# A change to a kernel

A Trainium2 kernel in raw Bass for eight cores. Each change is traced through the code before it is run; then its result is given, and at the end why.

## The reference

~~~python
import jax, jax.numpy as jnp
from jax import lax
import numpy as np
D_MODEL = 1024
BATCH = 8
SEQ = 2048
DEPTH = 4
N_MIXERS = 2
EXPAND = 2
D_INNER = EXPAND * D_MODEL
CHUNK = 128
A_GROUPS = 8
CONV_W = 3
EPS = 1e-6
N_A = (DEPTH + 1) // 2
N_B = DEPTH // 2
kernel_name = "hybrid_gmlp_shortconv_trunk"
def rmsnorm(x, g):
    xf = x.astype(jnp.float32)
    y = xf * lax.rsqrt(jnp.mean(xf * xf, axis=-1, keepdims=True) + EPS)
    return (y * g.astype(jnp.float32)).astype(x.dtype)
def mixer_a(h, w_in, v_norm_g, w_s, b_s, w_out):
    b, s, _ = h.shape
    u, v, z = jnp.split(h @ w_in, 3, axis=-1)
    v = rmsnorm(v, v_norm_g)
    vc = v.reshape(b, s // CHUNK, CHUNK, A_GROUPS, D_INNER // A_GROUPS)
    causal = jnp.tril(jnp.ones((CHUNK, CHUNK), dtype=bool))
    ws = jnp.where(causal[None], w_s, jnp.zeros((), w_s.dtype))
    mixed = jnp.einsum("gts,bnsgc->bntgc", ws, vc)
    mixed = mixed + jnp.transpose(b_s)[None, None, :, :, None]
    mixed = mixed.reshape(b, s, D_INNER)
    y = u * mixed * jax.nn.silu(z)
    return y @ w_out
def mixer_b(h, w_in, w_conv, w_out):
    s = h.shape[1]
    bg, cg, xs, z = jnp.split(h @ w_in, 4, axis=-1)
    xc = cg * xs
    xp = jnp.pad(xc, ((0, 0), (CONV_W - 1, 0), (0, 0)))
    conv = w_conv[0] * xp[:, 0:s, :]
    for k in range(1, CONV_W):
        conv = conv + w_conv[k] * xp[:, k:k + s, :]
    y = bg * conv * jax.nn.silu(z)
    return y @ w_out
def setup_inputs(seed: int = 0) -> dict:
    key = jax.random.key(seed)
    ks = jax.random.split(key, 12)
    f32 = jnp.float32
    x = jax.random.normal(ks[0], (BATCH, SEQ, D_MODEL), f32)
    norm_g = 1.0 + 0.02 * jax.random.normal(ks[1], (DEPTH, D_MODEL), f32)
    final_g = 1.0 + 0.02 * jax.random.normal(ks[2], (D_MODEL,), f32)
    a_w_in = jax.random.normal(ks[3], (N_A, D_MODEL, 3 * D_INNER), f32) * D_MODEL ** -0.5
    a_v_norm_g = 1.0 + 0.02 * jax.random.normal(ks[4], (N_A, D_INNER), f32)
    a_w_s = jax.random.normal(ks[5], (N_A, A_GROUPS, CHUNK, CHUNK), f32) * CHUNK ** -0.5
    a_b_s = 1.0 + 0.1 * jax.random.normal(ks[6], (N_A, A_GROUPS, CHUNK), f32)
    a_w_out = jax.random.normal(ks[7], (N_A, D_INNER, D_MODEL), f32) * D_INNER ** -0.5
    b_w_in = jax.random.normal(ks[8], (N_B, D_MODEL, 4 * D_INNER), f32) * D_MODEL ** -0.5
    b_w_conv = jax.random.normal(ks[9], (N_B, CONV_W, D_INNER), f32) * CONV_W ** -0.5
    b_w_out = jax.random.normal(ks[10], (N_B, D_INNER, D_MODEL), f32) * D_INNER ** -0.5
    return {"x": x, "norm_g": norm_g, "final_g": final_g,
            "a_w_in": a_w_in, "a_v_norm_g": a_v_norm_g, "a_w_s": a_w_s, "a_b_s": a_b_s,
            "a_w_out": a_w_out, "b_w_in": b_w_in, "b_w_conv": b_w_conv, "b_w_out": b_w_out}
def reference(x, norm_g, final_g, a_w_in, a_v_norm_g, a_w_s, a_b_s, a_w_out,
              b_w_in, b_w_conv, b_w_out):
    for i in range(DEPTH):
        h = rmsnorm(x, norm_g[i])
        j = i // N_MIXERS
        if i % N_MIXERS == 0:
            x = x + mixer_a(h, a_w_in[j], a_v_norm_g[j], a_w_s[j], a_b_s[j], a_w_out[j])
        else:
            x = x + mixer_b(h, b_w_in[j], b_w_conv[j], b_w_out[j])
    return rmsnorm(x, final_g)
~~~

## The kernel

This version passes the check below. Parts that the changes do not touch are left out, as marked.

~~~python
import numpy as np
from contextlib import ExitStack
import concourse.bass as bass
import concourse.mybir as mybir
from concourse.bass_utils import run_bass_kernel_spmd
F32 = mybir.dt.float32
F32R = mybir.dt.float32r
BF16 = mybir.dt.bfloat16
AF = mybir.ActivationFunctionType
ALU = mybir.AluOpType
AX = mybir.AxisListType
D = 1024
DI = 2048
SEQ = 2048
T = 1024
TB = 512
NTB = T // TB
NTC = T // 128
PC = 256
NPC = SEQ // PC
KD = D // 128
KI = DI // 128
# ... lines 23 to 25 left out
C_GF = C_GN + 32
C_GV = C_GF + 8
C_WC = C_GV + 32
C_MK = C_WC + 96
NCST = C_MK + 128
NSLOT = 3
# ... lines 32 to 34 left out
N_TILES = 2 * TILES_A + 2 * TILES_B
STAGES = [(l, p) for l in range(4) for p in range(2)]
LAST = len(STAGES) - 1
# ... lines 38 to 43 stand in the diff
def layer_base(l):
    return sum(TILES_A if i % 2 == 0 else TILES_B for i in range(l))
class Count:
    def __init__(self):
        self.uses = [0] * 8
        self.bank = 0
        self.psum = {}
        self.tile = {}
        self.tile_end = {}
# ... lines 53 to 56 left out
        self.wsum = {}
        self.square = {}
        self.add = {}
        self.root = {}
        self.h = {}
        self.held = -1
        self.y = {}
        self.y_ops = 0
        self._walk()
    def take(self, name, bank=None):
        if bank is None:
            bank = self.bank
            if bank == self.held:
                bank = (bank + 1) % 8
            self.bank = (bank + 1) % 8
        self.uses[bank] += 1
        self.psum[name] = (bank, self.uses[bank])
    def load(self, name, slot=None):
        if slot is None:
            slot = self.next_slot
# ... lines 77 to 82 left out
    def weight_sums(self, *tile):
        for i in range(4):
            self.wsum[tile + (i,)] = len(self.wsum) + 1
    def norm(self, s, g0, k, last=False):
# ... lines 87 to 90 left out
    def _walk(self):
        for s, (l, p) in enumerate(STAGES):
# ... lines 93 to 121 left out
            if is_a(s):
                for nq in range(2 if s else 0):
# ... lines 124 to 127 left out
                    for t0 in (0, 2):
# ... lines 129 to 133 left out
                            self.square_v(s, nb, tc)
                        for tc in (p0 + 4, p1 + 4):
# ... lines 136 to 142 stand in the diff
                        self.take((s, part, "z", g), bank[0])
                    for i, (m, jj, tb) in enumerate(UZ_ORDER):
                        self.take((s, m, 2 * g + jj, tb), 4 + i % 4)
# ... lines 146 to 151 left out
                    self.tile_end[s, "uz", g] = (s, "m", 2 * g + 1, NTB - 1)
# ... lines 153 to 155 left out
            else:
                for j in range(KI):
                    self.weight_sums(s, "b", j)
                    self.load((s, "b", j))
                    for u in range(2):
                        for part, bank in (("a1", BA), ("a2", BA), ("e", BE), ("b1", BB), ("b2", BB), ("b3", BB), ("c", BC)):
                            self.take((s, part, u, j), bank[u])
                        if j == 0:
                            self.take((s, "root", u), BE[u])
                            self.root[s, u] = len(self.root) + 1
                    self.y[s, j] = self.y_ops = self.y_ops + 1
                    self.tile_end[s, "b", j] = (s, "b3", 1, j)
                self.bank = 0
            if s < LAST:
                for dp in range(4):
                    self.load((s, "o", dp), GSLOT if dp == 2 and is_a(s + 1) else None)
                    for dd in range(2):
                        for tb in range(NTB):
# ... lines 174 to 191 left out
def build_program():
# ... lines 193 to 195 left out
    cst_d = nc.dram_tensor("cst", [128, NCST], F32, kind="ExternalInput").ap()
    wsb_d = nc.dram_tensor("wsb", [2, 128, 2048], F32, kind="ExternalInput").ap()
    out_d = nc.dram_tensor("out", [128, NPC, KD, PC], F32, kind="ExternalOutput").ap()
    N = Count()
    es = ExitStack()
    with es:
# ... lines 202 to 204 left out
        def sem(name):
            return es.enter_context(nc.semaphore(name))
        x_sb = sb("x_sb", [128, KD, SEQ], F32)
        hT = sb("hT", [128, KD, T], BF16)
        y_sb = sb("y_sb", [128, KI, T], BF16)
        side = sb("side", [128, 16384], BF16)
        wslot = [sb(f"wslot{i}", [128, 4096], BF16) for i in range(NSLOT)]
        cst = sb("cst_sb", [128, NCST], F32)
        wsb = sb("wsb_sb", [128, 2048], F32)
        eps_t = sb("eps_t", [128, 1], F32)
        sq = [sb(f"sq{i}", [128, TB], F32) for i in range(2)]
# ... lines 216 to 221 left out
        ssvs = sb("ssvs", [128, NTC], F32)
        rstdv = sb("rstdv", [128, NTC], F32)
        rstdt = sb("rstdt", [128, NTC], F32)
        gx = sb("gx", [128, 2 * T + 2], F32)
        xcb = gx[:, 0:T + 2]
        wsTs = [xcb[:, i * TB:(i + 1) * TB].bitcast(BF16).rearrange("p (a c) -> p a c", a=NTC) for i in range(2)]
# ... lines 228 to 233 stand in the diff
        sz = tsz + [conv[:, i * TB:(i + 1) * TB] for i in range(2)]
        junk = [conv[:, i * TB:i * TB + TB // 2].bitcast(BF16) for i in range(2)]
        halo = sb("halo", [128, 2, KI, 2], F32)
        banks = [es.enter_context(nc.psum_tensor(f"bank{i}", [128, 512], F32)) for i in range(8)]
        wextra = side[:, 0:4096]
        wsum = [side[:, i * 4096:(i + 1) * 4096] for i in range(2)]
        vsum = [side[:, i * 2048:(i + 1) * 2048].rearrange("p (k c) -> p k c", k=4) for i in range(4)]
        hsum = [side[:, 8192 + i * 2048:8192 + (i + 1) * 2048].rearrange("p (k t) -> p k t", k=4) for i in range(4)]
        hq = [[hT[:, 4 * i:4 * i + 4, tb * TB:(tb + 1) * TB] for tb in range(2)] for i in range(2)]
# ... lines 243 to 245 left out
        full = [sem(f"full{b}") for b in range(8)]
        emptied = [sem(f"emptied{b}") for b in range(8)]
        x_in = [sem(f"x_in{q}") for q in range(NPC)]
        cst_in = sem("cst_in")
        wsb_in = sem("wsb_in")
        w_in = [[sem(f"w_in{i}_{h}") for h in range(2)] for i in range(NSLOT + 2)]
# ... lines 252 to 261 left out
        ssv_done = sem("ssv_done")
        ssvs_done = sem("ssvs_done")
        vln_done = sem("vln_done")
        vroot_done = sem("vroot_done")
        masked = sem("masked")
        wb_done = sem("wb_done")
        y_done = sem("y_done")
# ... lines 269 to 274 stand in the diff
        wsum_vec = sem("wsum_vec")
        tap1_done = sem("tap1_done")
        conv_done = sem("conv_done")
        last_square = sem("last_square")
        last_sum = sem("last_sum")
        last_gain = sem("last_gain")
        out_done = sem("out_done")
        stored = sem("stored")
        def a_count(s):
            return sum(is_a(i) for i in range(s))
# ... lines 285 to 288 left out
        def b_halos(s):
            return 1 + sum(1 for i in range(s) if not is_a(i) and STAGES[i][1] == 0) * KI
        def quarters(tile):
# ... lines 292 to 297 stand in the diff
            W = tile.rearrange("p (k c) -> p k c", k=KD)
            return W[:, 0:4, :], W[:, 4:8, :]
        def sqv(q):
            return sq_ring[:, q * 2048:(q + 1) * 2048].rearrange("p (k t) -> p k t", k=KD)
        def tensor_program(e):
            def bank_for(name):
                b, n = N.psum[name]
                if n > 1:
                    e.wait_ge(emptied[b], n - 1)
                return b
            def wait_emptied(name):
                b, n = N.psum[name]
                e.wait_ge(emptied[b], n)
            def wait_tile(name):
                slot, n, _ = N.tile[name]
# ... lines 313 to 351 left out
            def make_root(name, sx, g0, n):
                b = bank_for(name)
                e.wait_ge(sum_done, N.add[sx, g0, KD - 1])
                a, c = (g0 // TB) % 2, g0 % TB
                e.matmul(banks[b][:, 0:n], lhsT=ones_f[:, :].bitcast(F32R), rhs=acc[a][:, c:c + n].bitcast(F32R), start=True, stop=True).then_inc(full[b], 1)
# ... lines 357 to 389 left out
            for s, (l, p) in enumerate(STAGES):
                o = 1 - p
                if is_a(s):
# ... lines 393 to 401 left out
                    else:
                        e.wait_ge(h_done, N.h[s, 1, KD - 1])
                        e.wait_ge(hsum_done, 4 * s + 4)
                        for nq in range(2):
# ... lines 406 to 412 left out
                            def m1(tc):
                                bank_for((s, "a1", "v", nq, tc))
                                product("a1", tc, hq[0][0], A11, True)
                            def m5(tc):
                                bank_for((s, "e", "v", nq, tc))
                                e.wait_ge(wsum_vec, N.wsum[s, "v", nq, 0])
                                product("e", tc, hsum[0], vsum[0], True)
                            def m6(tc):
                                wait_emptied((s, "a1", "v", nq, tc))
                                e.wait_ge(wsum_vec, N.wsum[s, "v", nq, 1])
                                product("b1", tc, hsum[1], vsum[1], False)
                            def m2(tc):
                                product("a2", tc, hq[1][0], A12, False)
                            def m7(tc):
                                wait_emptied((s, "b1", "v", nq, tc))
                                e.wait_ge(wsum_vec, N.wsum[s, "v", nq, 2])
                                product("b2", tc, hsum[2], vsum[2], False)
                            def m3(tc):
                                e.wait_ge(wsum_vec, N.wsum[s, "v", nq, 3])
                                product("c", tc, hq[1][1], vsum[3], False)
                            def m4(tc):
                                wait_emptied((s, "b2", "v", nq, tc))
                                product("b3", tc, hsum[3], A22, False)
                            for t0 in (0, 2):
# ... lines 437 to 449 left out
                                m4(t0 + 1)
                    if s == 0:
                        e.wait_ge(hsum_done, 4)
# ... lines 453 to 458 stand in the diff
                            b, _ = N.psum[s, part, "z", g]
                            for k in range(4):
                                i = e.matmul(banks[b][:, :], lhsT=left[:, k, :], rhs=right[:, k, :], start=(fresh and k == 0), stop=(k == 3), skip_group_check=True)
                            i.then_inc(full[b], 1)
                        def u_group(jj, tb):
                            b = bank_for((s, "u", 2 * g + jj, tb))
# ... lines 465 to 477 stand in the diff
                        e.wait_ge(wsum_vec, N.wsum[s, "z", g, 0])
                        product("e", S[:, 0], hsum[0], True)
                        u_group(0, 0)
                        wait_emptied((s, "a1", "z", g))
                        e.wait_ge(wsum_vec, N.wsum[s, "z", g, 2])
# ... lines 483 to 491 stand in the diff
                        product("b2", S[:, 2], hsum[2], False)
                        e.wait_ge(wsum_vec, N.wsum[s, "z", g, 3])
# ... lines 494 to 496 left out
                        wait_emptied((s, "b2", "z", g))
                        product("b3", Z22, hsum[3], False)
# ... lines 499 to 505 stand in the diff
                    e.wait_ge(hsum_done, 4 * s + 4)
                    for j in range(KI):
                        W = quarters(wait_tile((s, "b", j)))
                        S = quarters(wsum[j % 2])
                        def product(name, u, left, right, fresh):
                            b, _ = N.psum[s, name, u, j]
                            for k in range(4):
                                i = e.matmul(banks[b][:, :], lhsT=left[:, u, k, :], rhs=right[:, k, :], start=(fresh and k == 0), stop=(k == 3), skip_group_check=True)
                            i.then_inc(full[b], 1)
                        def m1(u):
                            bank_for((s, "a1", u, j))
                            product("a1", u, W[:, Q11], hq[0][0], True)
                        def m5(u):
                            bank_for((s, "e", u, j))
                            e.wait_ge(wsum_vec, N.wsum[s, "b", j, 0])
                            product("e", u, S[:, 0], hsum[0], True)
                        def m6(u):
                            wait_emptied((s, "a1", u, j))
                            e.wait_ge(wsum_vec, N.wsum[s, "b", j, 1])
                            product("b1", u, S[:, 1], hsum[1], False)
                        def m2(u):
                            product("a2", u, W[:, Q12], hq[1][0], False)
                        def m7(u):
                            wait_emptied((s, "b1", u, j))
                            e.wait_ge(wsum_vec, N.wsum[s, "b", j, 2])
                            product("b2", u, S[:, 2], hsum[2], False)
                        def m3(u):
                            e.wait_ge(wsum_vec, N.wsum[s, "b", j, 3])
                            product("c", u, S[:, 3], hq[1][1], False)
                        def m4(u):
                            wait_emptied((s, "b2", u, j))
                            product("b3", u, W[:, Q22], hsum[3], False)
# ... lines 538 to 612 left out
        def scalar_program(e):
            def wait_full(name):
                b, n = N.psum[name]
                e.wait_ge(full[b], n)
                return b
            def wait_emptied(name):
                b, n = N.psum[name]
                e.wait_ge(emptied[b], n)
# ... lines 621 to 626 left out
            def make_root(name, g0, n):
                root_from(name, rstd[:, g0 % T:g0 % T + n], n)
# ... lines 629 to 682 left out
            for s, (l, p) in enumerate(STAGES):
                o = 1 - p
                if is_a(s):
# ... lines 686 to 690 left out
                    for nq in range(2 if s else 0):
                        n0, n1 = 2 * nq, 2 * nq + 1
                        def seed(tc):
                            a = wait_full((s, "a1", "v", nq, tc))
                            b, n = N.psum[s, "b1", "v", nq, tc]
                            e.wait_ge(emptied[b], n - 1)
                            e.activation(out=banks[b][:, :], in_=banks[a][:, :], func=AF.Copy).then_inc(emptied[a], 1)
                        def fifth(tc, before):
                            b = wait_full((s, "e", "v", nq, tc))
                            if before:
                                e.wait_ge(copied_v, N.copied[(s,) + before])
                            e.activation(out=tm[tc % 2][:, :], in_=banks[b][:, :], func=AF.Copy).then_inc(emptied[b], 1)
# ... lines 703 to 706 left out
                        for t0 in (0, 2):
# ... lines 708 to 717 left out
                            wait_emptied((s, "b2", "v", nq, t1))
                            square_v(s, n1, t1 + 4, tm[1][:, :])
                            b = wait_full((s, "b3", "v", nq, t0))
                            square_v(s, n1, t0, banks[b][:, :])
                            b = wait_full((s, "c", "v", nq, t1))
# ... lines 723 to 738 stand in the diff
                                e.wait_ge(x_in[t0 // PC + 1], 16)
                                square(s, t0, TB, k)
                        a = wait_full((s, "a1", "z", g))
                        b, n = N.psum[s, "b1", "z", g]
# ... lines 743 to 764 stand in the diff
                else:
                    lb = l // 2
                    for j in range(KI):
                        n = b_tile(s, j)
                        w2 = C_WC + lb * 48 + 32 + j
                        for u in range(2):
                            a = wait_full((s, "a1", u, j))
# ... lines 772 to 824 left out
        def vector_program(e):
            def wait_full(name):
                b, n = N.psum[name]
                e.wait_ge(full[b], n)
                return b
            def wait_emptied(name):
                b, n = N.psum[name]
                e.wait_ge(emptied[b], n)
# ... lines 833 to 846 left out
            def v_weight_sum(sx, nq, i):
# ... lines 848 to 860 left out
                elif i == 2:
                    e.tensor_tensor(out=vsum[2], in0=A11, in1=A21, op=ALU.subtract).then_inc(wsum_vec, 1)
                else:
                    e.wait_ge(wsum_vec, N.wsum[sx, "v", nq, 1])
                    e.tensor_tensor(out=vsum[3], in0=A12, in1=vsum[1], op=ALU.subtract).then_inc(wsum_vec, 1)
            def z_weight_sums(sx, g):
                slot, m, _ = N.tile[sx, "uz", g]
# ... lines 868 to 874 stand in the diff
                e.wait_ge(wsum_vec, N.wsum[sx, "z", g, 0])
# ... lines 876 to 881 stand in the diff
                e.wait_ge(h_done, N.h[sx, 1, KD - 1])
                if i % 2:
                    e.wait_ge(hsum_done, n + i)
                e.tensor_tensor(out=hsum[i], in0=a, in1=b, op=ALU.subtract).then_inc(hsum_done, 1)
# ... lines 886 to 907 left out
            def make_wb(s, g):
                ws_g = wsb[:, g * 128:(g + 1) * 128]
                e.tensor_tensor(out=wsTs[g % 2], in0=ws_g.unsqueeze(1).broadcast_to([128, NTC, 128]),
                                in1=rstdv[:, :].unsqueeze(2).broadcast_to([128, NTC, 128]), op=ALU.mult).then_inc(wb_done, 1)
# ... lines 912 to 925 left out
            for s, (l, p) in enumerate(STAGES):
                o = 1 - p
                la = lb = l // 2
                if is_a(s):
# ... lines 930 to 938 left out
                    for nq in range(2 if s else 0):
                        n0, n1 = 2 * nq, 2 * nq + 1
                        def seed_c(tc):
# ... lines 942 to 946 left out
                        def output_22(tc):
                            b = wait_full((s, "b2", "v", nq, tc))
                            e.tensor_tensor(out=tm[tc % 2][:, :], in0=banks[b][:, :], in1=tm[tc % 2][:, :], op=ALU.add).then_inc(emptied[b], 1)
                        def copy_22(tc):
                            wait_emptied((s, "b2", "v", nq, tc))
                            e.tensor_copy(out=y_sb[:, 4 * n1:4 * n1 + 4, (tc + 4) * 128:(tc + 5) * 128], in_=tm[tc % 2][:, :].rearrange("p (a c) -> p a c", a=4)).then_inc(copied_v, 1)
                        def copy_squared(part, nb, tc, u):
                            b, _ = N.psum[s, part, "v", nq, u]
                            e.wait_ge(ssv_done, N.ssv[s, nb, tc])
                            e.tensor_copy(out=y_sb[:, 4 * nb:4 * nb + 4, tc * 128:(tc + 1) * 128], in_=banks[b][:, :].rearrange("p (a c) -> p a c", a=4)).then_inc(emptied[b], 1)
# ... lines 957 to 972 stand in the diff
                            if ahead:
                                v_weight_sum(s, 1, 2)
# ... lines 975 to 979 left out
                    e.wait_ge(ssv_done, N.ssv[s, 3, NTC - 1] if s == 0 else N.ssv[s, 3, 3])
                    e.tensor_reduce(out=ssvs[:, :], in_=ssv[:, :].rearrange("p (a c) -> p a c", c=4), axis=AX.X, op=ALU.add).then_inc(ssvs_done, 1)
# ... lines 982 to 988 stand in the diff
                            c = C_GV + la * 16 + j
                            b = wait_full((s, "m", j, tb))
                            if N.y[s, j, tb] > 1:
                                e.wait_ge(y_done, N.y[s, j, tb] - 1)
                            e.scalar_tensor_tensor(out=tm[1][:, :].rearrange("p (a c) -> p a c", a=4),
                                                   in0=banks[b][:, :].rearrange("p (a c) -> p a c", a=4), scalar=cst[:, c:c + 1],
                                                   in1=bb_g.unsqueeze(1).broadcast_to([128, 4, 128]), op0=ALU.mult, op1=ALU.add).then_inc(emptied[b], 1)
                        def gated(jj, tb):
# ... lines 997 to 999 left out
                            else:
                                wait_emptied((s, ("a2", "c", "b3")[2 * jj + tb], "z", g))
                            e.tensor_tensor(out=sz[2 * jj + tb], in0=banks[b][:, :], in1=sz[2 * jj + tb], op=ALU.mult).then_inc(emptied[b], 1)
                        def finish_y(jj, tb):
                            j = 2 * g + jj
                            wait_emptied((s, "u", j, tb))
                            wait_emptied((s, "m", j, tb))
# ... lines 1007 to 1013 stand in the diff
                        b = wait_full((s, "b1", "z", g))
                        wait_emptied((s, "e", "z", g))
                        c, n = N.psum[s, "c", "z", g]
                        e.wait_ge(emptied[c], n - 1)
                        e.tensor_tensor(out=banks[c][:, :], in0=banks[b][:, :], in1=tm[0][:, :], op=ALU.add).then_inc(emptied[b], 1)
# ... lines 1019 to 1048 left out
                    def output_22(u, j):
                        b = wait_full((s, "b2", u, j))
                        e.tensor_tensor(out=tm[u][:, :], in0=banks[b][:, :], in1=tm[u][:, :], op=ALU.add).then_inc(emptied[b], 1)
                    def finish_y(j):
                        e.wait_ge(conv_done, b_tile(s, j))
                        wait_emptied((s, "b3", 1, j))
                        e.wait_ge(gate1_done, b_tile(s, j))
                        e.tensor_tensor(out=y_sb[:, j, :], in0=gate[:, :], in1=conv[:, :], op=ALU.mult).then_inc(y_done, 1)
# ... lines 1057 to 1151 left out
        def gpsimd_program(e):
# ... lines 1153 to 1166 left out
            for s, (l, p) in enumerate(STAGES):
# ... lines 1168 to 1176 left out
                else:
                    for j in range(KI):
                        load((s, "b", j), base + j)
                    ob = base + 16
                for dp in range(4):
                    if N.tile[s, "o", dp][0] == GSLOT:
                        e.wait_ge(y_done, N.y[s, KI - 1, NTB - 1] if is_a(s) else N.y[s, KI - 1])
                        if not is_a(s) and p == 0:
                            e.wait_ge(halo_set, b_halos(s) + KI)
                    load((s, "o", dp), ob + dp)
        def sync_program(e):
            stores = 0
# ... lines 1189 to 1197 left out
            e.dma_start(out=cst[:, :], in_=cst_d[:, :]).then_inc(cst_in, 16)
# ... lines 1199 to 1201 left out
            slot, first, second = N.tile[0, "v", 3]
            e.wait_ge(w_in[slot][0], first)
            e.wait_ge(w_in[slot][1], second)
            e.dma_start(out=wsb[:, :], in_=wsb_d[0]).then_inc(wsb_in, 16)
            for q in range(4, NPC):
                input_x(q)
            e.wait_ge(y_done, N.y[1, KI - 1, NTB - 1])
            e.dma_start(out=wsb[:, :], in_=wsb_d[1]).then_inc(wsb_in, 16)
            for tb in range(NTB):
                for k0 in (0, 4):
                    e.wait_ge(out_done, 8 * tb + k0 + 4)
                    stores += output_y(tb * TB, TB, k0, k0 + 4)
# ... lines 1214 to 1226 left out
        def _(e):
# ... lines 1228 to 1252 left out
    a1 = np.ascontiguousarray(v).reshape(4, 128, 4096)
    plain = a1[0].copy()
    if first:
        a1[0] = v[0].reshape(128, KD, 2, 256).transpose(0, 2, 1, 3).reshape(128, 4096)
    u = wr[:, :, 0:DI].reshape(128, KD, 8, 2, 128)
    z = wr[:, :, 2 * DI:3 * DI].reshape(128, KD, 8, 2, 128)
    uz = np.stack([u, z], axis=0)
    a2 = np.ascontiguousarray(uz.transpose(3, 1, 4, 0, 2, 5)).reshape(8, 128, 4096)
# ... lines 1261 to 1264 left out
    b1 = np.ascontiguousarray(t.transpose(5, 0, 3, 1, 4, 2, 6)).reshape(KI, 128, 4096)
# ... lines 1266 to 1283 left out
    cst = _consts(f(norm_g), f(final_g), f(a_v_norm_g), f(b_w_conv))
    wsb = _spatial(f(a_w_s), f(a_b_s))
# ... lines 1286 to 1302 left out
~~~

## The check

Each version is built for the chip and then run in the instruction-level simulator with its race detector on. The run must end, and the outputs must be finite and agree with the reference within bounds. A version can fail by a data race, a semaphore race, a deadlock, NaN or inf, wrong values, a read of memory that it has not written, or a refusal by the build. The simulator fills memory that was never written with NaN and refuses most reads of bytes that still belong to an earlier tile.

## Change 1, to the kernel above

~~~diff
--- before.py
+++ after.py
@@ -38,6 +38,8 @@
 LAST_BLOCKS = ((0, TB), (TB, PC), (TB + PC, PC))
 BA, BB, BC, BE = (0, 4), (1, 5), (2, 6), (3, 7)
 Q11, Q12, Q21, Q22 = range(4)
+M_ORDER = ((0, 0), (1, 1), (1, 0), (0, 1))
+Y_ORDER = ((0, 0), (1, 1), (0, 1), (1, 0))
 UZ_ORDER = (("u", 0, 0), ("u", 0, 1), ("m", 0, 0), ("m", 0, 1), ("u", 1, 0), ("m", 1, 0), ("u", 1, 1), ("m", 1, 1))
 def is_a(s):
     return STAGES[s][0] % 2 == 0
@@ -136,7 +138,21 @@
                             self.copied[s, n1, tc] = len(self.copied) + 1
                     for nb in (n0, n1):
                         self.tile_end[s, "v", nb] = (s, "b3", "v", nq, 3)
-                for g in range(8):
+                for g in range(8 if s else 0):
+                    self.weight_sums(s, "uz", g)
+                    self.load((s, "uz", g))
+                    for u in range(2):
+                        for part, bank in (("a1", BA), ("a2", BA), ("b1", BB), ("b2", BB), ("b3", BB), ("c", BC)):
+                            self.take((s, part, "zu"[u], g), bank[u])
+                    for i, name in enumerate((("e", "z", g), ("e", "u", g)) + tuple(("m", 2 * g + jj, tb) for jj, tb in M_ORDER)):
+                        self.take((s,) + name, BE[i % 2])
+                    for t in range(NTB if g == 7 else 0):
+                        self.take((s, "root", t), (BA[0], BC[0])[t])
+                        self.root[s, t] = len(self.root) + 1
+                    for jj, tb in Y_ORDER:
+                        self.y[s, 2 * g + jj, tb] = self.y_ops = self.y_ops + 1
+                    self.tile_end[s, "uz", g] = (s, "m", 2 * g + M_ORDER[-1][0], M_ORDER[-1][1])
+                for g in range(0 if s else 8):
                     self.weight_sums(s, "z", g)
                     self.load((s, "uz", g))
                     for part, bank in (("a1", BA), ("a2", BA), ("e", BE), ("b1", BB), ("b2", BB), ("b3", BB), ("c", BC)):
@@ -228,6 +244,7 @@
         gate = gx[:, T + 2:2 * T + 2]
         gslot = gx[:, 0:2 * T].bitcast(BF16)
         zsum = [side[:, i * 2048:(i + 1) * 2048].rearrange("p (i k c) -> p i k c", i=4, k=4) for i in range(2)]
+        uzsum = [side[:, i * 4096:(i + 1) * 4096].rearrange("p (i m k c) -> p i m k c", i=4, m=2, k=4) for i in range(2)]
         tsz = [gate[:, i * TB:(i + 1) * TB] for i in range(2)]
         tm = [sb(f"tm{i}", [128, TB], F32) for i in range(2)]
         conv = sb("conv", [128, T], F32)
@@ -269,6 +286,7 @@
         head_set = sem("head_set")
         copied_v = sem("copied_v")
         silu22_done = sem("silu22_done")
+        gated22_done = sem("gated22_done")
         tap2_done = sem("tap2_done")
         gate1_done = sem("gate1_done")
         hsum_done = sem("hsum_done")
@@ -292,6 +310,8 @@
             return tile.rearrange("p (q u k c) -> p q u k c", q=4, u=2, k=4)
         def uz_tile(s, g):
             return wbuf[N.tile[s, "uz", g][0]].rearrange("p (a m k c) -> p a m k c", a=2, m=2, k=KD)
+        def wb_count(s, g):
+            return 8 * a_count(s) + g + 1
         def uz_count(s, g):
             return 8 * a_count(s) + g + 1
         def halves(tile):
@@ -453,6 +473,69 @@
                     for g in range(8):
                         wait_tile((s, "uz", g))
                         W = uz_tile(s, g)
+                        def m_group(jj, tb):
+                            j = 2 * g + jj
+                            b = bank_for((s, "m", j, tb))
+                            for q in range(4):
+                                tc = tb * 4 + q
+                                i = e.matmul(banks[b][:, q * 128:(q + 1) * 128], lhsT=y_sb[:, j, tc * 128:(tc + 1) * 128], rhs=wsTs[g % 2][:, tc, :], start=True, stop=True)
+                            i.then_inc(full[b], 1)
+                        if s:
+                            S = uzsum[g % 2]
+                            def product(part, u, left, right, fresh):
+                                b, _ = N.psum[s, part, "zu"[u], g]
+                                for k in range(4):
+                                    i = e.matmul(banks[b][:, :], lhsT=left[:, 1 - u, k, :], rhs=right[:, k, :], start=(fresh and k == 0), stop=(k == 3), skip_group_check=True)
+                                i.then_inc(full[b], 1)
+                            def m1(u):
+                                bank_for((s, "a1", "zu"[u], g))
+                                product("a1", u, W[:, 0, :, 0:4], hq[0][0], True)
+                            def m5(u):
+                                bank_for((s, "e", "zu"[u], g))
+                                e.wait_ge(wsum_vec, N.wsum[s, "uz", g, 1])
+                                product("e", u, S[:, 1], hsum[0], True)
+                            def m6(u):
+                                wait_emptied((s, "a1", "zu"[u], g))
+                                e.wait_ge(wsum_vec, N.wsum[s, "uz", g, 2])
+                                product("b1", u, S[:, 2], hsum[1], False)
+                            def m2(u):
+                                wait_emptied((s, "a1", "zu"[u], g))
+                                product("a2", u, W[:, 0, :, 4:8], hq[1][0], False)
+                            def m7(u):
+                                wait_emptied((s, "b1", "zu"[u], g))
+                                e.wait_ge(wsum_vec, N.wsum[s, "uz", g, 0])
+                                product("b2", u, S[:, 0], hsum[2], False)
+                            def m3(u):
+                                wait_emptied((s, "b1", "zu"[u], g))
+                                e.wait_ge(wsum_vec, N.wsum[s, "uz", g, 3])
+                                product("c", u, S[:, 3], hq[1][1], False)
+                            def m4(u):
+                                wait_emptied((s, "b2", "zu"[u], g))
+                                product("b3", u, W[:, 1, :, 4:8], hsum[3], False)
+                            m1(0)
+                            m1(1)
+                            m5(0)
+                            m2(0)
+                            m6(0)
+                            m5(1)
+                            m6(1)
+                            e.wait_ge(wb_done, wb_count(s, g))
+                            if g == 0:
+                                wait_emptied((s, "b3", "v", 1, 3))
+                            m_group(0, 0)
+                            m_group(1, 1)
+                            m7(0)
+                            m7(1)
+                            m3(0)
+                            m2(1)
+                            m4(0)
+                            m_group(1, 0)
+                            m3(1)
+                            m4(1)
+                            for t in range(NTB if g == 7 else 0):
+                                make_root((s, "root", t), s - 1, o * T + t * TB, TB)
+                            m_group(0, 1)
+                            continue
                         Z11, Z12, Z21, Z22 = (W[:, jj, 1, 4 * kh:4 * kh + 4, :] for jj in range(2) for kh in range(2))
                         S = zsum[g % 2]
                         def product(part, left, right, fresh):
@@ -465,13 +548,6 @@
                             for k in range(KD):
                                 i = e.matmul(banks[b][:, :], lhsT=W[:, jj, 0, k, :], rhs=hT[:, k, tb * TB:(tb + 1) * TB], start=(k == 0), stop=(k == KD - 1))
                             i.then_inc(full[b], 1)
-                        def m_group(jj, tb):
-                            j = 2 * g + jj
-                            b = bank_for((s, "m", j, tb))
-                            for q in range(4):
-                                tc = tb * 4 + q
-                                i = e.matmul(banks[b][:, q * 128:(q + 1) * 128], lhsT=y_sb[:, j, tc * 128:(tc + 1) * 128], rhs=wsTs[g % 2][:, tc, :], start=True, stop=True)
-                            i.then_inc(full[b], 1)
                         bank_for((s, "a1", "z", g))
                         product("a1", Z11, hq[0][0], True)
                         bank_for((s, "e", "z", g))
@@ -483,9 +559,9 @@
                         product("b1", S[:, 1], hsum[1], False)
                         product("a2", Z12, hq[1][0], False)
                         u_group(0, 1)
-                        e.wait_ge(wb_done, uz_count(s, g))
+                        e.wait_ge(wb_done, wb_count(s, g))
                         if g == 0:
-                            wait_emptied((s, "v", 3, NTC - 1) if s == 0 else (s, "b3", "v", 1, 3))
+                            wait_emptied((s, "v", 3, NTC - 1))
                         m_group(0, 0)
                         wait_emptied((s, "b1", "z", g))
                         e.wait_ge(wsum_vec, N.wsum[s, "z", g, 2])
@@ -499,7 +575,7 @@
                         m_group(1, 0)
                         u_group(1, 1)
                         for t in range(NTB if g == 7 else 0):
-                            make_root((s, "root", t), s - 1 if s else 0, o * T + t * TB, TB)
+                            make_root((s, "root", t), s, o * T + t * TB, TB)
                         m_group(1, 1)
                 else:
                     e.wait_ge(h_done, N.h[s, 1, KD - 1])
@@ -723,16 +799,53 @@
                             square_v(s, n0, t1 + 4, banks[b][:, :])
                             b = wait_full((s, "b3", "v", nq, t1))
                             square_v(s, n1, t1, banks[b][:, :])
-                    for g in range(8):
-                        def silu(jj, tb, src):
-                            j = 2 * g + jj
-                            if g:
-                                e.wait_ge(y_done, N.y[s, j - 2, tb])
-                            elif s:
-                                e.wait_ge(y_done, N.y[s, 0, 0] - 1)
-                            return e.activation(out=sz[2 * jj + tb], in_=src, func=AF.Silu)
+                    def row_scale():
+                        e.wait_ge(ssvs_done, a_count(s) + 1)
+                        e.activation(out=rstdv[:, :], in_=ssvs[:, :], func=AF.Ln, scale=1.0 / DI, bias=eps_t[:, 0:1]).then_inc(vln_done, 1)
+                        e.wait_ge(vln_done, a_count(s) + 1)
+                        e.activation(out=rstdv[:, :], in_=rstdv[:, :], func=AF.Exp, scale=-0.5).then_inc(vroot_done, 1)
+                    def silu_for(j, tb, src):
+                        if j > 1:
+                            e.wait_ge(y_done, N.y[s, j - 2, tb])
+                        elif s:
+                            e.wait_ge(y_done, N.y[s, 0, 0] - 1)
+                        return e.activation(out=sz[2 * (j % 2) + tb], in_=src, func=AF.Silu)
+                    def make_wb(g):
+                        for tc in range(NTC):
+                            i = e.activation(out=wsTs[g % 2][:, tc, :], in_=wsb[:, g * 128:(g + 1) * 128], func=AF.Copy, scale=rstdv[:, tc:tc + 1])
+                        i.then_inc(wb_done, 1)
+                    for g in range(8 if s else 0):
+                        def seed(u):
+                            a = wait_full((s, "a1", "zu"[u], g))
+                            b, n = N.psum[s, "b1", "zu"[u], g]
+                            e.wait_ge(emptied[b], n - 1)
+                            e.activation(out=banks[b][:, :], in_=banks[a][:, :], func=AF.Copy).then_inc(emptied[a], 1)
+                        def fifth(u):
+                            b = wait_full((s, "e", "zu"[u], g))
+                            e.activation(out=tm[u][:, :], in_=banks[b][:, :], func=AF.Copy).then_inc(emptied[b], 1)
+                        seed(0)
+                        if g == 0:
+                            row_scale()
+                        fifth(0)
+                        seed(1)
+                        b = wait_full((s, "a2", "z", g))
+                        silu_for(2 * g, 0, banks[b][:, :]).then_inc(emptied[b], 1)
+                        if g:
+                            e.wait_ge(gated22_done, uz_count(s, g) - 9)
+                        fifth(1)
+                        wait_emptied((s, "b2", "z", g))
+                        silu_for(2 * g + 1, 1, tm[0][:, :]).then_inc(silu22_done, 1)
+                        b = wait_full((s, "c", "z", g))
+                        silu_for(2 * g, 1, banks[b][:, :]).then_inc(emptied[b], 1)
+                        b = wait_full((s, "b3", "z", g))
+                        silu_for(2 * g + 1, 0, banks[b][:, :]).then_inc(emptied[b], 1)
+                        if g < 7:
+                            make_wb(g + 1)
+                    for t in range(NTB if s else 0):
+                        make_root((s, "root", t), o * T + t * TB, TB)
+                    for g in range(0 if s else 8):
                         def next_square(i):
-                            if s == 0 and 1 <= g <= 6 and 3 * (g - 1) + i < 2 * KD:
+                            if 1 <= g <= 6 and 3 * (g - 1) + i < 2 * KD:
                                 n = 3 * (g - 1) + i
                                 t0, k = T + (n // KD) * TB, n % KD
                                 e.wait_ge(x_in[t0 // PC], 16)
@@ -743,22 +856,19 @@
                         e.wait_ge(emptied[b], n - 1)
                         e.activation(out=banks[b][:, :], in_=banks[a][:, :], func=AF.Copy).then_inc(emptied[a], 1)
                         if g == 0:
-                            e.wait_ge(ssvs_done, a_count(s) + 1)
-                            e.activation(out=rstdv[:, :], in_=ssvs[:, :], func=AF.Ln, scale=1.0 / DI, bias=eps_t[:, 0:1]).then_inc(vln_done, 1)
-                            e.wait_ge(vln_done, a_count(s) + 1)
-                            e.activation(out=rstdv[:, :], in_=rstdv[:, :], func=AF.Exp, scale=-0.5).then_inc(vroot_done, 1)
+                            row_scale()
                         b = wait_full((s, "e", "z", g))
                         e.activation(out=tm[0][:, :], in_=banks[b][:, :], func=AF.Copy).then_inc(emptied[b], 1)
                         b = wait_full((s, "a2", "z", g))
-                        silu(0, 0, banks[b][:, :]).then_inc(emptied[b], 1)
+                        silu_for(2 * g, 0, banks[b][:, :]).then_inc(emptied[b], 1)
                         next_square(0)
                         b = wait_full((s, "c", "z", g))
-                        silu(0, 1, banks[b][:, :]).then_inc(emptied[b], 1)
+                        silu_for(2 * g, 1, banks[b][:, :]).then_inc(emptied[b], 1)
                         wait_emptied((s, "b2", "z", g))
-                        silu(1, 1, tm[0][:, :]).then_inc(silu22_done, 1)
+                        silu_for(2 * g + 1, 1, tm[0][:, :]).then_inc(silu22_done, 1)
                         next_square(1)
                         b = wait_full((s, "b3", "z", g))
-                        silu(1, 0, banks[b][:, :]).then_inc(emptied[b], 1)
+                        silu_for(2 * g + 1, 0, banks[b][:, :]).then_inc(emptied[b], 1)
                         next_square(2)
                         for t in range(NTB if g == 7 else 0):
                             make_root((s, "root", t), o * T + t * TB, TB)
@@ -868,7 +978,7 @@
                 W, S = uz_tile(sx, g), zsum[g % 2]
                 Z11, Z12, Z21, Z22 = (W[:, jj, 1, 4 * kh:4 * kh + 4, :] for jj in range(2) for kh in range(2))
                 if g == 0:
-                    wait_full((sx, "e", "v", 1, 3) if sx else (sx, "v", 1, NTC - 1))
+                    wait_full((sx, "v", 1, NTC - 1))
                 e.wait_ge(w_in[slot][0], m)
                 e.tensor_tensor(out=S[:, 0], in0=Z21, in1=Z22, op=ALU.add).then_inc(wsum_vec, 1)
                 e.tensor_tensor(out=S[:, 2], in0=Z11, in1=Z21, op=ALU.subtract).then_inc(wsum_vec, 1)
@@ -876,6 +986,23 @@
                 e.tensor_tensor(out=S[:, 1], in0=S[:, 0], in1=Z11, op=ALU.subtract).then_inc(wsum_vec, 1)
                 e.wait_ge(wsum_vec, N.wsum[sx, "z", g, 2])
                 e.tensor_tensor(out=S[:, 3], in0=Z12, in1=S[:, 1], op=ALU.subtract).then_inc(wsum_vec, 1)
+            def uz_weight_sum(sx, g, i):
+                slot, m, _ = N.tile[sx, "uz", g]
+                W, S = uz_tile(sx, g), uzsum[g % 2]
+                A11, A12, A21, A22 = (W[:, jj, :, 4 * kh:4 * kh + 4] for jj in range(2) for kh in range(2))
+                if g == 0:
+                    wait_full((sx, ("e", "e", "b1", "b1")[i], "v", 1, 3))
+                if i == 0:
+                    e.wait_ge(w_in[slot][0], m)
+                    e.tensor_tensor(out=S[:, 0], in0=A11, in1=A21, op=ALU.subtract).then_inc(wsum_vec, 1)
+                elif i == 1:
+                    e.tensor_tensor(out=S[:, 1], in0=A21, in1=A22, op=ALU.add).then_inc(wsum_vec, 1)
+                elif i == 2:
+                    e.wait_ge(wsum_vec, N.wsum[sx, "uz", g, 1])
+                    e.tensor_tensor(out=S[:, 2], in0=S[:, 1], in1=A11, op=ALU.subtract).then_inc(wsum_vec, 1)
+                else:
+                    e.wait_ge(wsum_vec, N.wsum[sx, "uz", g, 2])
+                    e.tensor_tensor(out=S[:, 3], in0=A12, in1=S[:, 2], op=ALU.subtract).then_inc(wsum_vec, 1)
             def hidden_sums(sx, i):
                 n = 4 * sx
                 a, b = ((hq[0][1], hq[0][0]), (hq[1][1], hsum[0]), (hq[1][1], hq[0][1]), (hq[1][0], hsum[1]))[i]
@@ -957,16 +1084,21 @@
                         for t0 in (0, 2):
                             ahead = nq == 0 and t0 == 2
                             t1 = t0 + 1
+                            last = nq == 1 and t0 == 2
                             seed_c(t0)
                             if ahead:
                                 v_weight_sum(s, 1, 0)
-                            elif t0 == 2:
-                                z_weight_sums(s, 0)
+                            elif last:
+                                uz_weight_sum(s, 0, 0)
+                                uz_weight_sum(s, 0, 1)
                             seed_c(t1)
                             output_22(t0)
                             copy_22(t0)
                             if ahead:
                                 v_weight_sum(s, 1, 1)
+                            elif last:
+                                uz_weight_sum(s, 0, 2)
+                                uz_weight_sum(s, 0, 3)
                             output_22(t1)
                             copy_22(t1)
                             copy_squared("c", n0, t0 + 4, t0)
@@ -982,7 +1114,70 @@
                     e.wait_ge(vroot_done, a_count(s) + 1)
                     e.wait_ge(masked, la + 1)
                     make_wb(s, 0)
-                    for g in range(8):
+                    for g in range(8 if s else 0):
+                        bb_g = wsb[:, 1024 + g * 128:1024 + (g + 1) * 128]
+                        def seed_c(u):
+                            b = wait_full((s, "b1", "zu"[u], g))
+                            wait_emptied((s, "e", "zu"[u], g))
+                            c, n = N.psum[s, "c", "zu"[u], g]
+                            e.wait_ge(emptied[c], n - 1)
+                            e.tensor_tensor(out=banks[c][:, :], in0=banks[b][:, :], in1=tm[u][:, :], op=ALU.add).then_inc(emptied[b], 1)
+                        def output_22(u):
+                            b = wait_full((s, "b2", "zu"[u], g))
+                            e.tensor_tensor(out=tm[u][:, :], in0=banks[b][:, :], in1=tm[u][:, :], op=ALU.add).then_inc(emptied[b], 1)
+                        def weight_sum_ahead(i):
+                            if g < 7:
+                                uz_weight_sum(s, g + 1, i)
+                        def mixed(jj, tb):
+                            j = 2 * g + jj
+                            c = C_GV + la * 16 + j
+                            i = M_ORDER.index((jj, tb))
+                            b = wait_full((s, "m", j, tb))
+                            if i > 1:
+                                e.wait_ge(y_done, N.y[s, 2 * g + Y_ORDER[i - 2][0], Y_ORDER[i - 2][1]])
+                            else:
+                                e.wait_ge(y_done, N.y[s, 2 * g, 0] - 1)
+                            e.scalar_tensor_tensor(out=sq[i % 2][:, :].rearrange("p (a c) -> p a c", a=4),
+                                                   in0=banks[b][:, :].rearrange("p (a c) -> p a c", a=4), scalar=cst[:, c:c + 1],
+                                                   in1=bb_g.unsqueeze(1).broadcast_to([128, 4, 128]), op0=ALU.mult, op1=ALU.add).then_inc(emptied[b], 1)
+                        def gated(part, jj, tb):
+                            b = wait_full((s, part, "u", g))
+                            wait_emptied((s, part, "z", g))
+                            i = 2 * jj + tb
+                            e.tensor_tensor(out=sz[i], in0=banks[b][:, :], in1=sz[i], op=ALU.mult).then_inc(emptied[b], 1)
+                        def gated_22():
+                            wait_emptied((s, "b2", "u", g))
+                            e.wait_ge(silu22_done, uz_count(s, g))
+                            e.tensor_tensor(out=sz[3], in0=tm[1][:, :], in1=sz[3], op=ALU.mult).then_inc(gated22_done, 1)
+                        def finish_y(part, jj, tb):
+                            j = 2 * g + jj
+                            if part:
+                                wait_emptied((s, part, "u", g))
+                            else:
+                                e.wait_ge(gated22_done, uz_count(s, g) - 8)
+                            wait_emptied((s, "m", j, tb))
+                            e.tensor_tensor(out=y_sb[:, j, tb * TB:(tb + 1) * TB], in0=sz[2 * jj + tb], in1=sq[M_ORDER.index((jj, tb)) % 2][:, :], op=ALU.mult).then_inc(y_done, 1)
+                        seed_c(0)
+                        weight_sum_ahead(0)
+                        seed_c(1)
+                        weight_sum_ahead(1)
+                        mixed(0, 0)
+                        output_22(0)
+                        mixed(1, 1)
+                        weight_sum_ahead(2)
+                        output_22(1)
+                        gated("a2", 0, 0)
+                        gated_22()
+                        finish_y("a2", 0, 0)
+                        finish_y(None, 1, 1)
+                        mixed(1, 0)
+                        gated("c", 0, 1)
+                        weight_sum_ahead(3)
+                        mixed(0, 1)
+                        gated("b3", 1, 0)
+                        finish_y("c", 0, 1)
+                        finish_y("b3", 1, 0)
+                    for g in range(0 if s else 8):
                         bb_g = wsb[:, 1024 + g * 128:1024 + (g + 1) * 128]
                         def mixed(jj, tb):
                             j = 2 * g + jj
@@ -1007,7 +1202,7 @@
                             e.tensor_tensor(out=y_sb[:, j, tb * TB:(tb + 1) * TB], in0=sz[2 * jj + tb], in1=tm[1][:, :], op=ALU.mult).then_inc(y_done, 1)
                         def next_square(i):
                             n = 3 * (g - 1) + i
-                            if s == 0 and 1 <= g <= 6 and n < 2 * KD:
+                            if 1 <= g <= 6 and n < 2 * KD:
                                 add_square(s, T + (n // KD) * TB, TB, n % KD)
                         if 0 < g < 7:
                             z_weight_sums(s, g + 1)
~~~

### Trace

1. Diff hunks in order.
 - `M_ORDER`, `Y_ORDER`: new orders of the m groups and y writes.
 - `_walk`: for s > 0, groups g take a1..c for "z" and "u" in `BA`/`BB`/`BC`, e and m in `BE` (3, 7), roots in banks 0 and 2; `N.y` is numbered by `Y_ORDER`. s = 0 keeps the old groups.
 - `uzsum`: side 0:4096 and 4096:8192.
 - `gated22_done`: new semaphore. `wb_count`: new name, same formula as `uz_count`.
 - Tensor: new seven-product path for s > 0, `m_group` moved up.
 - Scalar: `row_scale`, `silu_for`, `make_wb` on this engine for g+1, new group loop.
 - Vector: `uz_weight_sum`, calls in the v part, new group loop using `sq` and `tm`.
 - Not in the diff: the gpsimd and sync programs, which wait on `N.y`.

2. PSUM use, group g of stage 1. Bank 3 takes e z, m(0,0), m(1,0); bank 7 takes e u, m(1,1), m(0,1). Tensor issues m5(0), m5(1), m(0,0), m(1,1), m(1,0), m(0,1): same order per bank. m(0,0) waits for `fifth(0)`, m(1,0) for `mixed(0,0)`, m(0,1) for `mixed(1,1)`. Bank 0 takes a1 z, a2 z, and at g = 7 root 0; bank 1 takes b1, b2, b3; bank 2 c, then root 1. Root 0 needs a2 z emptied by `silu_for(2 * g, 0, ...)`; root 1 needs c z emptied by the second silu. Both are issued without needing the root. The counts agree.

3. Does a cycle exist among the engines? Vector `seed_c(1)` needs `fifth(1)`, which follows the a2 z silu; m2(0) precedes m6(0) on tensor, so that silu can run. For g > 0 `fifth(1)` also waits `gated22_done >= uz_count(s, g) - 9`: in stage 1, a_count = 1, g = 1 gives 8+2-9 = 1, set by group 0's `gated_22`, which vector reaches before group 1. But `fifth(1)` overwrites `tm[1]`, whose last reader is that `gated_22`: covered. `gated("a2", 0, 0)` needs a2 u, issued by tensor after m3(0), which needs only b1 z emptied. m4(1) needs `output_22(1)`, earlier on vector than that gate. No cycle is visible. In stage 4, a_count = 2, `uz_count(4, 0) - 8` = 9, and eight increments came from stage 1: consistent.

4. `uz_weight_sum` for g = 0 overwrites the v sums. S[:, 0] and S[:, 1] cover side 0:2048, `vsum[0]`; the wait is `full` of e v 1 3, the last reader. S[:, 2] and S[:, 3] cover `vsum[1]`; the wait is b1 v 1 3. For g = 1, `uzsum[1]` lies on `vsum[2]` and `vsum[3]`, written after `seed_c(1)` saw b1 u of group 0, and matmuls complete in program order, as the Trainium skill's TensorE page says. Group 2 reuses `uzsum[0]` while group 1 runs; b1 z of group 1 puts group 0's products in the past.

5. `make_wb` on scalar writes `wsTs[(g+1) % 2]` after `wait_full((s, "b3", "z", g))`. That matmul follows group g-1's `m_group(0, 1)` on tensor, so the previous readers are finished. It also follows tensor's wait on `wb_done` for g, so `masked` and the vector engine's group-0 increment come before scalar's increments. Counts in stage 1 go 9 to 16, one writer at a time. The operands are SBUF with a `[128,1]` scale, legal for an ACTIVATE.

6. Vector scratch: `mixed(1, 0)` reuses `sq[0]` and waits for `N.y[s, 2g, 0]`, the write that read it; `mixed(0, 1)` reuses `sq[1]` and waits for `N.y[s, 2g+1, 1]`. Those are `Y_ORDER[0]` and `[1]`. Covered.

7. Who else uses `N.y`, now that its order has changed? In stage 1, g = 7 the four numbers run: base+1 for y[1,14,0], base+2 for y[1,15,1], base+3 for y[1,14,1], base+4 for y[1,15,0]. The sync program has `e.wait_ge(y_done, N.y[1, KI - 1, NTB - 1])`, that is N.y[1,15,1] = base+2, then `e.dma_start(out=wsb[:, :], in_=wsb_d[1])`. The index once named the final write and now names the second of four.

8. What does vector still do after base+2? Its order is `finish_y("a2", 0, 0)`, `finish_y(None, 1, 1)`, `mixed(1, 0)`, `gated("c", 0, 1)`, `mixed(0, 1)`, and so on. `finish_y(None, 1, 1)` raises `y_done` to base+2 and releases the sync DMA. `mixed(1, 0)` and `mixed(0, 1)` then read `bb_g = wsb[:, 1024 + 7 * 128:1024 + 8 * 128]`, columns 1920:2048, inside the DMA's destination. `mixed(0, 1)` itself waits for only base+2. Nothing on the sync queue waits for either read: before this wait come only the `input_x` loads. The DMA write and the two vector reads are unordered. Earlier groups' reads and scalar's `make_wb` reads of `wsb` are in the past by then, so the conflict is with exactly those two.

9. The gpsimd wait has the same index. In stage 4, `is_a(5)` holds, so the "o" dp = 2 tile goes to `GSLOT` and gpsimd waits `y_done` for `N.y[4, 15, 1]`, again the second of the last four. `gslot` covers gx columns 0:2048: `wsTs[1]` (512:1024), which group 7's `m_group(0, 1)` may still read, and nearly all of `sz[1]`, which `gated("c", 0, 1)` writes and `finish_y("c", 0, 1)` reads afterwards. The body of `load` is left out; the printed wait alone does not order these. This is a second instance, three stages later.

10. Could the DMA's slowness hide step 8? A start of about 2 µs may let the reads return the old bytes, but the absence of an ordering stays on every schedule, and the race detector is on. Values might even come out right.

11. Weighing: banks, semaphore counts and the new sums hold as printed. The stale index in the sync program lets the reload of `wsb` start with two stage-1 reads of it outstanding; the `GSLOT` load has the like fault in stage 4. The first is met earlier and depends on no timing. The forecast is a data race on `wsb`, between the sync DMA and `mixed(1, 0)` or `mixed(0, 1)` in group 7 of stage 1.

Verdict before the run: it fails with a data race (chance of passing: 4 in 100).

### Result

The version failed with a data race.

~~~text
RaceCondition: Single-core race (core 0)
WRITE(wsb_sb) without proper synchronization with prior op READ(wsb_sb) which is DVE instruction #457, but this WRITE is only synchronized with DVE instructions through #456. The current op is SDMA packets on HWDGE queue of SP (qSPDynamicHW) engines 0,1,2,3,4,5,6,7,8,9,10,11,12,13,14,15 (#10 on engine 0).
Prior Instruction I-16817 : DVE TensorScalarPtr out=[dt.float32@sq0_set:[[512, 128], [1, 512]]] in=[dt.float32@bank3_set:[[512, 128], [1, 512]], dt.float32@cst_sb_set+55:[[296, 128], [1, 1]], dt.float32@wsb_sb_set+1920:[[2048, 128], [0, 4], [1, 128]]] op0=AluOpType.mult reverse0=False op1=AluOpType.add reverse1=False apply_transpose=False is_tensor_scalar_addr=False is_scalar_tensor_tensor=True is_tensor_tensor_scan=False negate_second_output=False  update:S[emptied3]++1
Current Instruction I-21660 :  SP DMACopy out=[dt.float32@wsb_sb_set:[[2048, 128], [1, 2048]]] in=[dt.float32@wsb_set+262144:[[2048, 128], [1, 2048]]] queue=qSPDynamicHW mode=Copy oob_is_err=True cce_op=AluOpType.bypass single_packet=False ant_dge_precooked=True  update:S[wsb_in]+=16
~~~

## Trying a fix

Steps 7 and 8 found it: DVE #457, reading `bank3` and `wsb_sb` from 1920, is `mixed(1, 0)`; SP's reload knows DVE only through #456. Both that wait and step 9's gpsimd wait can take the last number of `Y_ORDER`, `N.y[s, 15, 0]`.

~~~diff
--- before.py
+++ after.py
@@ -1376,5 +1376,5 @@
                 for dp in range(4):
                     if N.tile[s, "o", dp][0] == GSLOT:
-                        e.wait_ge(y_done, N.y[s, KI - 1, NTB - 1] if is_a(s) else N.y[s, KI - 1])
+                        e.wait_ge(y_done, N.y[s, KI - 1, Y_ORDER[-1][1] if s else NTB - 1] if is_a(s) else N.y[s, KI - 1])
                         if not is_a(s) and p == 0:
                             e.wait_ge(halo_set, b_halos(s) + KI)
@@ -1401,5 +1401,5 @@
             for q in range(4, NPC):
                 input_x(q)
-            e.wait_ge(y_done, N.y[1, KI - 1, NTB - 1])
+            e.wait_ge(y_done, N.y[1, KI - 1, Y_ORDER[-1][1]])
             e.dma_start(out=wsb[:, :], in_=wsb_d[1]).then_inc(wsb_in, 16)
             for tb in range(NTB):
~~~

The awaited count becomes base+4, raised by `finish_y("b3", 1, 0)`, which follows both mixed reads of `wsb` and, in stage 4, the last uses of `wsTs[1]` and `sz[1]`. Stage 0 keeps its old index. No count changes, and vector needs neither load to reach that write, so no cycle arises. The remaining risk is a left-out wait that still takes tb = 1, or the m group (15, 1), as the last. A pass is more likely than not. Chance of passing: 66 in 100.

The patched version passed the check.

The run confirms that both waits in the patch let the check pass; the patched version was not run on a chip. It cures the fault: `finish_y("b3", 1, 0)` comes after both late `wsb` reads. Both loads now wait for group 7's last y write: the `wsb` reload in stage 1 and the `GSLOT` load in stage 4. The gpsimd hunk was not tested alone. Keeping stage 0's old index rests on numbering in left-out lines.

## Why change 1 failed

Overwriting `wsb` needs a wait that covers its last reader: the detector's message and the order of the vector program both say so. Before the change the same wait passed; its numbering of y is left out, so it likely named the last write there.

A chip is exposed too: the overview page calls unsynchronised access a real hazard, and the reads could take the next mixer-A layer's biases (not run).

The trace in hindsight. The forecast was right. Steps 7 and 8 decided it, naming the very pair.

False:
- Step 2, "the second silu": c z is emptied by scalar's third silu, `silu_for(2 * g, 1, ...)`; the `tm[0]` silu comes before it. The counts still agree.
- Step 3, "needs only b1 z emptied": `m3` also waits `N.wsum[s, "uz", g, 3]`.
- Step 4, "written after `seed_c(1)` saw b1 u": `weight_sum_ahead(0)` comes before `seed_c(1)`, after b1 z; still safe, since that product follows the old readers.
- Step 8, "only the `input_x` loads": the cst load, the `w_in` waits and the first wsb load come before as well.
- Step 10, "A start of about 2 µs": the DMA page gives HWDGE about 0.6 µs to the first byte; 2 µs is the whole fixed cost.

Step 7's "once named the final write" rests on left-out lines, as does step 9's `load`. The patched version mends step 9's second fault as well, but no run showed that fault.

To carry over. When a change reorders numbered completions, look up every wait, in any engine's program, that names one as "the last", and recompute which reads and writes of the awaited buffers still follow that count.
